# A change to a kernel

A Trainium2 kernel in Tile. Each change is traced through the code before it is run; then its result is given, and at the end why.

## The inputs

From the reference program:

~~~python
D_MODEL = 1024
BATCH = 1
SEQ = 512
DEPTH = 1
N_META = 16
A_HEADS = 4
A_DK = 64
A_DV = 2 * A_DK
B_HEADS = 4
B_DQ = 128
B_DC = 256
B_DV = 128
IDX_HEADS = 8
IDX_DIM = 64
IDX_TOPK_MAX = 256
REL_BUCKETS = 32
REL_MAX_DIST = 128
N_BIAS_HEADS = A_HEADS + B_HEADS
D_FF = 2816
Q_BLOCK = 128
EPS = 1e-6
A_SCALE = A_DK ** -0.5
B_SCALE = B_DC ** -0.5
IN_SIZES = (
    A_HEADS * 2 * A_DK,
    A_HEADS * 2 * A_DK,
    A_HEADS * A_DV,
    B_HEADS * B_DQ,
    B_DC,
    IDX_HEADS * IDX_DIM,
    IDX_DIM,
    IDX_HEADS,
)
N_IN = sum(IN_SIZES)
IN_SPLITS = [int(v) for v in np.cumsum(IN_SIZES)[:-1]]
D_MIX = A_HEADS * A_DV + B_HEADS * B_DV
kernel_name = 'hymba_diffattn_dsa_macaron'
_drawn_inputs = setup_inputs
def setup_inputs(seed: int = 0) -> dict:
    key = jax.random.key(seed)
    ks = jax.random.split(key, 32)
    f32 = jnp.float32
    def nrm(k, shape, scale):
        return jax.random.normal(k, shape, f32) * scale
    def gain(k, shape):
        return 1.0 + 0.02 * jax.random.normal(k, shape, f32)
    L = DEPTH
    return {
        'x': nrm(ks[0], (BATCH, SEQ, D_MODEL), 1.0),
        'meta_tokens': nrm(ks[1], (N_META, D_MODEL), 1.0),
        'rel_bias': nrm(ks[2], (REL_BUCKETS, N_BIAS_HEADS), 0.1),
        'ffn1_norm': gain(ks[3], (L, D_MODEL)),
        'ffn1_w_gate': nrm(ks[4], (L, D_MODEL, D_FF), D_MODEL ** -0.5),
        'ffn1_w_up': nrm(ks[5], (L, D_MODEL, D_FF), D_MODEL ** -0.5),
        'ffn1_w_down': nrm(ks[6], (L, D_FF, D_MODEL), D_FF ** -0.5),
        'mix_norm': gain(ks[7], (L, D_MODEL)),
        'w_in': nrm(ks[8], (L, D_MODEL, N_IN), D_MODEL ** -0.5),
        'a_q_norm': gain(ks[9], (L, A_DK)),
        'a_k_norm': gain(ks[10], (L, A_DK)),
        'a_lambda_q1': nrm(ks[11], (L, A_DK), 0.1),
        'a_lambda_k1': nrm(ks[12], (L, A_DK), 0.1),
        'a_lambda_q2': nrm(ks[13], (L, A_DK), 0.1),
        'a_lambda_k2': nrm(ks[14], (L, A_DK), 0.1),
        'a_subln': gain(ks[15], (L, A_DV)),
        'b_kv_norm': gain(ks[16], (L, B_DC)),
        'b_w_uk': nrm(ks[17], (L, B_HEADS, B_DQ, B_DC), B_DQ ** -0.5),
        'b_q_norm': gain(ks[18], (L, B_DC)),
        'b_w_uv': nrm(ks[19], (L, B_HEADS, B_DC, B_DV), B_DC ** -0.5),
        'w_out': nrm(ks[20], (L, D_MIX, D_MODEL), D_MIX ** -0.5),
        'ffn2_norm': gain(ks[21], (L, D_MODEL)),
        'ffn2_w_gate': nrm(ks[22], (L, D_MODEL, D_FF), D_MODEL ** -0.5),
        'ffn2_w_up': nrm(ks[23], (L, D_MODEL, D_FF), D_MODEL ** -0.5),
        'ffn2_w_down': nrm(ks[24], (L, D_FF, D_MODEL), D_FF ** -0.5),
    }
def setup_inputs(seed=0):
    import zlib
    import numpy as np
    out = dict(_drawn_inputs(seed))
    spreads = {}
    factors = {'ffn1_norm': 4.708,
     'mix_norm': 2.72,
     'a_q_norm': 5.233,
     'a_k_norm': 5.195,
     'a_lambda_k2': 3.114,
     'a_subln': 36.935,
     'b_kv_norm': 8.0,
     'b_q_norm': 8.0,
     'ffn2_norm': 22.063,
     'rel_bias': 5.934,
     'a_lambda_k1': 2.895}
    for name, (base, spread) in spreads.items():
        noise = np.random.default_rng([zlib.crc32(name.encode()), seed]).standard_normal(out[name].shape)
        drawn = base * np.exp(spread * noise) if base else spread * noise
        out[name] = __import__('jax').numpy.asarray(drawn.astype(out[name].dtype))
    for name, factor in factors.items():
        out[name] = (out[name] * factor).astype(out[name].dtype)
    return out
~~~

## The kernel

This version passes the check below. Parts that the changes do not touch are left out, as marked.

~~~python
import math
from contextlib import ExitStack, nullcontext
import numpy as np
import concourse.bass as bass
import concourse.tile as tile
from concourse import mybir
from concourse.act_sets import SETS
from concourse.masks import make_identity
from concourse._compat import with_exitstack
F32 = mybir.dt.float32
F32R = mybir.dt.float32r
AF = mybir.ActivationFunctionType
OP = mybir.AluOpType
AX = mybir.AxisListType
P = 128
D = 1024
KC = D // P
DFF = 2816
NF = DFF // P
SEQ = 512
META = 16
T = SEQ + META
NQ = SEQ // P
A_H = 4
DK = 64
B_H = 4
DC = 256
I_H = 8
I_D = 64
TOPK = min(256, SEQ // 4)
EPS = 1e-6
BIG = 1e30
BUCKETS = 32
MAX_DIST = 128
ETAB = T + P
LOG_EXP = [i for i, x in enumerate(SETS) if x.name == "natural_log_exp_and_others"][0]
LAM_INIT = 0.8 - 0.6 * math.exp(-0.3 * 0)
WSLOT = 4 * 264
PRM = {}
MARK = lambda label: None
O_QA, O_KA, O_VA, O_QB, O_CKV, O_IQ, O_IK, O_IW = 0, 512, 1024, 1536, 2048, 2304, 2816, 2880
G_F1, G_MIX, G_F2, G_SUB, G_BQ, G_AQ, G_AK, G_N = 0, 8, 16, 24, 25, 27, 28, 29
def f32(ap):
    return ap.bitcast(F32)
def kts(t):
    return META + P * (t + 1)
class Weights:
    def __init__(self, nc, pool, blocks):
        self.nc, self.pool, self.blocks = nc, pool, blocks
        self.raw, self.parts = {}, {}
        self.low = nc.vector
        self.limit = len(blocks)
        self.nload = self.nconv = self.nget = 0
    def load(self, parts=1):
        i = self.nload
        if i >= min(len(self.blocks), self.limit):
            return
        self.nload += 1
        b = self.blocks[i]
        t = self.pool.tile([P, WSLOT], F32, tag="raw", bufs=3, name=f"wr{i}")
        w = b.shape[1] // parts
        for x in range(parts):
            self.nc.sync.dma_start(t[:, x * w: (x + 1) * w], b[:, x * w: (x + 1) * w])
        self.raw[i] = t
    def conv(self, low=None, parts=1):
        i = self.nconv
        if i >= len(self.blocks):
            return
        while self.nload <= i:
            self.load()
        self.nconv += 1
        n = self.blocks[i].shape[1]
        r = self.raw.pop(i)
        hi = self.pool.tile([P, WSLOT], F32R, tag="whi", bufs=2, name=f"wh{i}")
        lo = self.pool.tile([P, WSLOT], F32R, tag="wlo", bufs=2, name=f"wl{i}")
        w = n // parts
        for x in range(parts):
            c = slice(x * w, (x + 1) * w)
            self.nc.scalar.activation(hi[:, c], r[:, c], AF.Copy)
            (low or self.low).tensor_sub(lo[:, c], r[:, c], f32(hi[:, c]))
        self.parts[i] = (hi, lo)
        self.load()
    def get(self, ahead=True):
        i = self.nget
        self.nget += 1
        while self.nconv <= i:
            self.conv()
        if ahead:
            while self.nconv <= i + 1 and self.nconv < len(self.blocks):
                self.conv()
        return self.parts.pop(i)
@with_exitstack
def layer(ctx: ExitStack, tc: tile.TileContext, xT, gcols, kvg, lamv, rel, onehot,
          w1g, w1u, w1d, w2g, w2u, w2d, win_t, win_n, win_c, uk, uv, wo, out):
    nc = tc.nc
    def at(name):
        o = PRM.get(name, 0)
        return tc.high_priority(offset=o) if o else nullcontext()
    def prm(name, d):
        return PRM.get(name, d)
    PE, V, A, G = nc.tensor, nc.vector, nc.scalar, nc.gpsimd
    pool = ctx.enter_context(tc.tile_pool(name="sb", bufs=1))
    wpool = ctx.enter_context(tc.tile_pool(name="wts", bufs=1))
    small = ctx.enter_context(tc.tile_pool(name="small", bufs=4))
    psum = ExitStack()
    def psum_pool(name):
        psum.close()
        return psum.enter_context(tc.tile_pool(name=name, bufs=1, space=bass.MemoryType.PSUM, reuse_waits="tile"))
    cur = [psum_pool("ps1")]
    dram = ctx.enter_context(tc.tile_pool(name="dram", bufs=1, space=bass.MemoryType.DRAM))
    def pa(name):
        return cur[0].tile([P, 2, 512], F32, tag="pa", bufs=3, name=name)
    def pb(name):
        return cur[0].tile([P, 512], F32, tag="pb", bufs=2, name=name)
    h0 = pool.tile([P, KC, T], F32, tag="h", name="h0")
    res = [h0]
    hg = pool.tile([P, 2 * KC * T], F32R, name="hg")
    hgh = hg[:, : KC * T].rearrange("p (c t) -> p c t", c=KC)
    hgl = hg[:, KC * T:].rearrange("p (c t) -> p c t", c=KC)
    AR = pool.tile([P, 2 * NF * T + 32], F32R, name="AR")
    FA = pool.tile([P, 6624], F32, name="FA")
    R = pool.tile([P, T], F32, name="R")
    sqr = pool.tile([P, 2, T], F32R, name="sqr")
    Rn = pool.tile([P, 5], F32, name="Rn")
    score_off = [0, 144, 144 + 272, 144 + 272 + 400]
    scores = [FA[:, score_off[t]: score_off[t] + kts(t)] for t in range(NQ)]
    sqs, vv = FA[:, 0:T], FA[:, T: 2 * T]
    TT = [FA[:, 1344 + i * T: 1344 + (i + 1) * T] for i in range(2)]
    tmp = [FA[:, 2400 + i * T: 2400 + (i + 1) * T] for i in range(6)]
    TB = [FA[:, 5568 + i * T: 5568 + (i + 1) * T] for i in range(2)]
# ... lines 131 to 148 left out
    ws = Weights(nc, wpool, blocks)
    gc = pool.tile([P, G_N], F32, name="gc")
    def log_exp_tables():
        ins = mybir.InstLoadActFuncSet(
            act_func_set_id=LOG_EXP, name=nc.get_next_instruction_name(),
            engine=mybir.EngineType.Activation, ins=[], outs=[])
        return tc.keep_in_program_order(A.add_instruction(ins))
# ... lines 156 to 164 left out
    ident = pool.tile([P, P], F32, name="ident")
    make_identity(nc, ident)
    onesr = pool.tile([P, P], F32R, name="onesr")
    epst = pool.tile([P, 1], F32, name="epst")
# ... lines 169 to 172 left out
    def rsqrt_start(o, ss, n):
        A.activation(o, ss, AF.Ln, scale=1.0 / n, bias=epst)
        A.activation(o, o, AF.Exp, scale=-0.5)
    def rsqrt_refine(o, ss, n, w):
        V.scalar_tensor_tensor(w, ss, n * EPS, o, op0=OP.add, op1=OP.mult)
        V.scalar_tensor_tensor(w, w, -0.5 / n, o, op0=OP.mult, op1=OP.mult)
        V.scalar_tensor_tensor(o, w, 1.5, o, op0=OP.add, op1=OP.mult)
    def rsqrt_small(ss, n):
        shp = [P, ss.shape[1]]
        y = small.tile(shp, F32, tag=f"ry{shp[1]}", bufs=2, name="ry")
        w = small.tile(shp, F32, tag=f"rw{shp[1]}", bufs=2, name="rw")
        rsqrt_start(y, ss, n)
        rsqrt_refine(y, ss, n, w)
        return y
    def halves(ap, n):
        return ap.rearrange("p (a b) -> p a b", a=2) if n > 512 else ap
    def split_h(m, goff, c0):
        g, h = gc[:, goff + m: goff + m + 1], res[0]
        A.activation(hgh[:, m, c0:], h[:, m, c0:], AF.Copy, scale=g)
        V.scalar_tensor_tensor(hgl[:, m, c0:], h[:, m, c0:], g, f32(hgh[:, m, c0:]),
                               op0=OP.mult, op1=OP.subtract)
    def square_h(m, c0, add):
        h = res[0]
        if m == 0:
            A.activation(sqs[:, c0:], h[:, m, c0:], AF.Square)
        else:
            t = TT[m % 2]
            A.activation(t[:, c0:], h[:, m, c0:], AF.Square)
            add.tensor_add(sqs[:, c0:], sqs[:, c0:], t[:, c0:])
    def rms_total(goff, c0):
        A.activation(sqr[:, 0, c0:], sqs[:, c0:], AF.Copy)
        V.tensor_sub(sqr[:, 1, c0:], sqs[:, c0:], f32(sqr[:, 0, c0:]))
        parts = [(0, T // 2), (T // 2, T)] if T - c0 > 512 else [(c0, T)]
        for a, b in parts:
            ps = pb("rms")[:, : b - a]
            for k in range(2):
                PE.matmul(ps, onesr, sqr[:, k, a:b], start=(k == 0), stop=(k == 1))
            rsqrt_start(R[:, a:b], ps, D)
            rsqrt_refine(R[:, a:b], ps, D, TT[0][:, a:b])
    kvgt = pool.tile([P, DC], F32, name="kvgt")
    lam = pool.tile([P, 1], F32, name="lam")
    gk = pool.tile([P, 1], F32, name="gk")
    gb = pool.tile([P, 2], F32, name="gb")
    gs = pool.tile([P, 1], F32, name="gs")
    dtab = dram.tile([I_H + 1, ETAB], F32, name="dtab")
    drep = dram.tile([I_H + 1, P, ETAB], F32, name="drep")
    oh = FA[:, 5568: 5568 + ETAB]
    rb = small.tile([BUCKETS + 1, I_H + 1], F32, tag="rb", bufs=1, name="rb")
# ... lines 221 to 225 left out
    G.dma_start(kvgt, bass.AP(tensor=kvg.tensor, offset=kvg.offset, ap=[[0, P], [1, DC]]))
    G.dma_start(lt, bass.AP(tensor=lamv.tensor, offset=lamv.offset, ap=[[0, P], [DK, 4], [1, DK]]))
    def mixer_constants():
        lsum = small.tile([P, 2], F32, tag="lsum", bufs=1, name="lsum")
        V.tensor_mul(lt[:, 0:2, :], lt[:, 0:2, :], lt[:, 2:4, :])
        V.reduce_sum(lsum, lt[:, 0:2, :], axis=AX.X)
        lexp = small.tile([P, 2], F32, tag="lexp", bufs=1, name="lexp")
        A.activation(lexp, lsum, AF.Exp)
        V.tensor_scalar(lam, lexp[:, 0:1], lexp[:, 1:2], LAM_INIT, op0=OP.subtract, op1=OP.add)
        V.tensor_scalar(gk, gc[:, G_AQ: G_AQ + 1], gc[:, G_AK: G_AK + 1], -(DK ** -0.5),
                        op0=OP.mult, op1=OP.mult)
        V.tensor_scalar_mul(gb, gc[:, G_BQ: G_BQ + 2], -(DC ** -0.5))
        V.tensor_scalar_mul(gs, gc[:, G_SUB: G_SUB + 1], 1.0 - LAM_INIT)
    def bias_table():
        ptab = pa("ptab")
        for i in range(2):
            PE.matmul(ptab[: I_H + 1, i, : ETAB // 2], rb,
                      oh[: BUCKETS + 1, i * (ETAB // 2): (i + 1) * (ETAB // 2)], start=True, stop=True)
        tabs = FA[:, 1344: 1344 + ETAB]
        A.activation(tabs[: I_H + 1, :].rearrange("p (a b) -> p a b", a=2), ptab[: I_H + 1, :, : ETAB // 2],
                     AF.Copy, scale=-1.0)
        G.dma_start(dtab, tabs[: I_H + 1, :])
        G.dma_start(drep, bass.AP(tensor=dtab.tensor, offset=dtab.offset,
                                  ap=[[ETAB, I_H + 1], [0, P], [1, ETAB]]))
    def load_bias(dst, hd):
        G.dma_start(dst, bass.AP(tensor=drep.tensor, offset=drep.offset + hd * P * ETAB + P - 1,
                                 ap=[[ETAB - 1, P], [1, T]]))
    def bias_win(tt, t):
        return tt[:, P * (NQ - 1 - t): T]
    ws.conv(parts=2)
# ... lines 256 to 267 left out
        def pv(ps):
            return ps[:, :, : T // 2] if n > 512 else ps[:, 0, :n]
        def mm(ps, wh, wl, nk, xh, xl, k0, ktot):
            wh = wh[:, : nk * P].rearrange("p (k m) -> p k m", k=nk)
            wl = wl[:, : nk * P].rearrange("p (k m) -> p k m", k=nk)
            for k in range(nk):
                kk = k0 + k
                for p_, (w, x) in enumerate(((wh, xh), (wh, xl), (wl, xh))):
                    for i, (a, b) in enumerate(cols):
                        PE.matmul(ps[:, i, : b - a], w[:, k, :], x[:, kk, a:b],
                                  start=(kk == 0 and p_ == 0), stop=(kk == ktot - 1 and p_ == 2))
# ... lines 279 to 305 left out
    hsave = dram.tile([P, KC, SEQ], F32, name="hsave")
    def post1(m):
        split_h(m, G_MIX, 0)
        square_h(m, 0, G)
        nc.sync.dma_start(hsave[:, m, :], h0[:, m, META:])
    MARK("ffn1")
    def after1():
        rms_total(G_F1, 0)
        with_tables.close()
# ... lines 315 to 318 left out
    SL = 4096
    slot = [AR[:, SL + i * 2080: SL + (i + 1) * 2080] for i in range(4)]
    kh, kl = [s[:, 0:T] for s in slot], [s[:, T: 2 * T] for s in slot]
    qh, ql = [s[:, 1056: 1568] for s in slot], [s[:, 1568: 2080] for s in slot]
    ikh, ikl = slot[3][:, 0:T], slot[3][:, T: 2 * T]
    qlh = [s[:, 0:1024].rearrange("p (c t) -> p c t", c=2) for s in slot]
    qll = [s[:, 1024:2048].rearrange("p (c t) -> p c t", c=2) for s in slot]
    VA = SL + 4 * 2080
    vah = AR[:, VA: VA + 2560].rearrange("p (j d) -> p j d", j=5)
    val = AR[:, VA + 2560: VA + 5120].rearrange("p (j d) -> p j d", j=5)
    CN = VA + 5120
    cnh = AR[:, CN: CN + 1280].rearrange("p (j d) -> p j d", j=5)
    cnl = AR[:, CN + 1280: CN + 2560].rearrange("p (j d) -> p j d", j=5)
    cth = AR[:, CN + 2560: CN + 3616].rearrange("p (c t) -> p c t", c=2)
    ctl = AR[:, CN + 3616: CN + 4672].rearrange("p (c t) -> p c t", c=2)
# ... lines 334 to 337 left out
    def tok(j):
        return (0, P) if j == 0 else (META + P * (j - 1), META + P * j)
    pe_q = []
    def fill(k):
        for _ in range(k):
            if pe_q:
                pe_q.pop(0)()
    def proj_t(ps, full, nfill=0):
        wh, wl = ws.get()
        wh = wh[:, :1024].rearrange("p (k m) -> p k m", k=KC)
        wl = wl[:, :1024].rearrange("p (k m) -> p k m", k=KC)
        cols = [(0, T // 2), (T // 2, T)] if full else [(META, T)]
        for k in range(KC):
            for p_, (w, x) in enumerate(((wh, hgh), (wh, hgl), (wl, hgh))):
                for i, (a, b) in enumerate(cols):
                    o = ps[:, i, : b - a] if full else ps[:, : b - a]
                    PE.matmul(o, w[:, k, :], x[:, k, a:b], start=(k == 0 and p_ == 0),
                              stop=(k == KC - 1 and p_ == 2))
            if nfill and k % nfill == nfill - 1:
                fill(1)
    def split_ps(hi, lo, src):
        A.activation(hi, src, AF.Copy)
        V.tensor_sub(lo, src, f32(hi))
    MARK("iq/ik")
    ws.low = G
    ws.limit = n_before_wo
# ... lines 364 to 366 left out
    wq = pool.tile([P, NQ, I_H], F32, name="wq")
    cau = TT[1]
    load_bias(cau, I_H)
    def natural(tiles, n, evac, nfill, mid=None):
        wn = [None, None]
        pts = {}
        for s in range(2):
# ... lines 374 to 378 left out
            for x, j in enumerate(tiles):
                if s == 0 and x % 2 == 0:
                    pts[x // 2] = pa("nat")
                ps = pts[x // 2][:, x % 2, :n]
                a, b = tok(j)
                for k in range(4):
                    kk = s * 4 + k
                    for p_, (w, xx) in enumerate(((wh, hgh), (wh, hgl), (wl, hgh))):
                        PE.matmul(ps, xx[:, kk, a:b], w[:, k, :], start=(kk == 0 and p_ == 0),
                                  stop=(kk == KC - 1 and p_ == 2))
                with at("nevac"):
                    if s == 1:
                        evac(x, j, ps)
                fill(nfill)
    def dots_unit(t, hd):
        c, b = hd // 2, 64 * (hd % 2)
        K = kts(t)
        parts = [(0, K)] if K <= 512 else [(0, K // 2), (K // 2, K)]
        for (u0, u1) in parts:
            ps = pb(f"dt{t}_{hd}")[:, : u1 - u0]
            with at("dotpe"):
                for p_, (l, r) in enumerate(((iqh, ikh), (iqh, ikl), (iql, ikh))):
                    PE.matmul(ps, l[c][b: b + 64, t * P: (t + 1) * P], r[b: b + 64, u0:u1],
                              start=(p_ == 0), stop=(p_ == 2))
            rl = tmp[hd % 2][:, u0:u1]
            with at("dota"):
                A.activation(rl, ps, AF.Relu, scale=I_D ** -0.5)
            sc = scores[t][:, u0:u1]
            with at("dotv"):
                if hd == 0:
                    V.scalar_tensor_tensor(sc, rl, wq[:, t, hd: hd + 1], bias_win(cau, t)[:, u0:u1],
                                           op0=OP.mult, op1=OP.add if t == 0 else OP.subtract)
                else:
                    V.scalar_tensor_tensor(sc, rl, wq[:, t, hd: hd + 1], sc, op0=OP.mult, op1=OP.add)
        if hd == I_H - 1:
            with tc.high_priority(offset=prm('topk', -1000)):
                if t == 0:
                    drop_lowest()
# ... lines 417 to 420 left out
    rlim = pool.tile([P, META], F32, name="rlim")
    G.memset(rlim, 3.3e38)
    G.affine_select(out=rlim, in_=rlim, pattern=[[-1, META]], compare_op=OP.is_ge, fill=-3.2e38,
                    base=META - TOPK, channel_multiplier=1)
    def drop_lowest():
        neg = small.tile([P, kts(0)], F32, tag="neg", bufs=1, name="neg")
        V.tensor_scalar_mul(neg, scores[0][:, ::-1], -1.0)
        for r in range(0, META, 8):
            m8 = small.tile([P, 8], F32, tag="m8", name="m8")
            V.max(m8, neg)
            V.tensor_tensor(m8, m8, rlim[:, r: r + 8], op=OP.min)
            V.match_replace(neg, m8, neg, -3e38)
        V.tensor_scalar(scores[0], neg[:, ::-1], -2e38, BIG, op0=OP.is_lt, op1=OP.mult)
    def topk_round(t):
        m8 = small.tile([P, 8], F32, tag="m8", name="m8")
        V.max(m8, scores[t])
        V.match_replace(scores[t], m8, scores[t], -3e38)
    def topk_mask(t):
        V.tensor_scalar(scores[t], scores[t], -2e38, BIG, op0=OP.is_gt, op1=OP.mult)
    css = small.tile([P, 5], F32, tag="css", bufs=1, name="css")
    craw = FA[:, 2400 + 2 * T: 2400 + 2 * T + 5 * DC].rearrange("p (j d) -> p j d", j=5)
    def ckv_evac(x, j, ps):
        rn = Rn[:, j: j + 1]
        if j > 0:
            V.tensor_scalar(wq[:, j - 1, :], ps[:, DC: DC + I_H], rn, rn, op0=OP.mult, op1=OP.mult)
            V.tensor_scalar_mul(wq[:, j - 1, :], wq[:, j - 1, :], I_H ** -0.5)
        A.activation(craw[:, j, :], ps[:, :DC], AF.Copy, scale=rn)
        sq = tmp[5][:, 0:DC]
        A.activation(sq, craw[:, j, :], AF.Square, accum_out=css[:, j: j + 1])
    def row_scales():
        rms_total(G_MIX, 0)
        pr = pb("rn")
        for j in range(5):
            a, b = tok(j)
            PE.transpose(pr[:, j * 32: (j + 1) * 32], R[:32, a:b], ident[:32, :32])
        V.tensor_copy(Rn, pr[:, : 160].rearrange("p (j c) -> p j c", j=5)[:, :, 0])
    def queue_dots(ts, hds):
        for t in ts:
            for hd in hds:
                pe_q.append(lambda t=t, hd=hd: dots_unit(t, hd))
    def ckv_norm():
        rc = rsqrt_small(css, DC)
        for j in range(5):
            V.scalar_tensor_tensor(craw[:, j, :], craw[:, j, :], rc[:, j: j + 1], kvgt,
                                   op0=OP.mult, op1=OP.mult)
        A.activation(cnh, craw, AF.Copy)
        V.tensor_sub(cnl, craw, f32(cnh))
    MARK("ckv")
    natural([1, 2, 3, 4, 0], DC + I_H, ckv_evac, 0, row_scales)
    load_bias(TT[0], 0)
    ps = pa("ik")
# ... lines 472 to 474 left out
    split_ps(ikh, ikl, tmp[0])
    dts = prm("dt", (3, 2, 1, 0))
    early = prm("early", 2)
    for c in range(4):
        ps = pa(f"iq{c}")[:, 0, :]
        proj_t(ps, False, prm("iqf", 1) if c > 1 else 0)
        split_ps(iqh[c], iql[c], ps)
        if c == 1:
            queue_dots(dts[:early], range(4))
    queue_dots(dts[:early], range(4, 8))
    queue_dots(dts[early:], range(8))
    if prm("ckvn", 0):
        ckv_norm()
    def ckv_finish():
        for c in range(2):
            transposes(lambda j, nr: craw[:nr, j, c * P: (c + 1) * P], cth[:, c, :], ctl[:, c, :], None)
    def transposes(src, dh, dl, gain, tiles=(0, 1, 2, 3, 4)):
        groups = [[0, 1, 2], [3, 4]] if 0 in tiles else [[1, 2, 3, 4]]
        pos = 0
        for g in groups:
            with at("hfpe"):
                pt = tr_bank()
                n = 0
                for j in g:
                    w = META if j == 0 else P
                    PE.transpose(pt[:, n: n + w], src(j, w), ident[:w, :w])
                    n += w
            if gain is None:
                split_ps(dh[:, pos: pos + n], dl[:, pos: pos + n], pt[:, :n])
            else:
                A.activation(dh[:, pos: pos + n], pt[:, :n], AF.Copy, scale=gain)
                V.scalar_tensor_tensor(dl[:, pos: pos + n], pt[:, :n], gain, f32(dh[:, pos: pos + n]),
                                       op0=OP.mult, op1=OP.subtract)
            pos += n
    tr_bank = lambda: pb("tr")
    kraw = craw
    kss = small.tile([P, 20], F32, tag="kss", bufs=1, name="kss")
    ncall = [0]
    def head_evac(x, j, ps):
        rn = Rn[:, j: j + 1]
        A.activation(kraw[:, x, :], ps, AF.Copy, scale=rn)
        sq = tmp[5][:, 0:DC]
        if ncall[0] in prm("cact", ()):
            for g in range(4):
                d = slice(g * DK, (g + 1) * DK)
                A.activation(sq[:, d], ps[:, d], AF.Square, scale=rn, accum_out=kss[:, 4 * x + g: 4 * x + g + 1])
        else:
            A.activation(sq, ps, AF.Square, scale=rn)
            V.reduce_sum(kss[:, 4 * x: 4 * x + 4], sq.rearrange("p (g d) -> p g d", g=4), axis=AX.X)
        ncall[0] += 1
    def heads_norm(nt):
        with at("hnorm"):
            rk = rsqrt_small(kss[:, : 4 * nt], DK)
            kv_ = kraw[:, :nt, :].rearrange("p j (g d) -> p (j g) d", g=4)
            V.tensor_mul(kv_, kv_, rk[:, :, None].to_broadcast([P, 4 * nt, DK]))
    def heads_finish(g, nt, dh, dl, gain):
        off = 0 if nt == 5 else 1
        for i in range(2):
            hd = 2 * g + i
            transposes(lambda j, nr: kraw[:nr, j - off, i * P: (i + 1) * P], dh[hd], dl[hd], gain,
                       (0, 1, 2, 3, 4) if nt == 5 else (1, 2, 3, 4))
    def va_evac(g):
        def f(x, j, ps):
            rn = Rn[:, j: j + 1]
            o = vah[:, j, g * DC: (g + 1) * DC]
            A.activation(o, ps, AF.Copy, scale=rn)
            V.scalar_tensor_tensor(val[:, j, g * DC: (g + 1) * DC], ps, rn, f32(o),
                                   op0=OP.mult, op1=OP.subtract)
        return f
    all5, q4 = [0, 1, 2, 3, 4], [1, 2, 3, 4]
    nf = prm("nf", (1, 1, 1))
    MARK("ka")
    if not prm("ckvn", 0):
        ckv_norm()
    natural(all5, DC, head_evac, nf[0], ckv_finish)
    heads_norm(5)
    MARK("qa")
    natural(q4, DC, head_evac, nf[1], lambda: heads_finish(0, 5, kh, kl, gk))
    heads_norm(4)
    MARK("va")
    natural(all5, DC, va_evac(0), nf[2], lambda: heads_finish(0, 4, qh, ql, None))
    while pe_q:
        fill(1)
    MARK("att")
    h2 = pool.tile([P, KC * T], F32R, tag="h", name="h2")
    aTh, aTl = [[x[:, i * 2048: (i + 1) * 2048].rearrange("p (c t) -> p c t", c=4) for x in (h2, hg)]
                for i in range(2)]
    MB = CN + 4672
    aMh = [AR[:META, MB: MB + 512], hg[:META, 4096:4608]]
    aMl = [AR[:META, MB + 512: MB + 1024], hg[:META, 4608:5120]]
    olh, oll = (hg[:, 5120 + i * 1024: 6144 + i * 1024].rearrange("p (c t) -> p c t", c=2) for i in range(2))
    pp2 = psum_pool("ps2")
    def bank(tag, bufs):
        return pp2.tile([P, 512], F32, tag=tag, bufs=bufs, name=f"p_{tag}")
    tr_bank = lambda: bank("ch", 2)
    uku, uvu, buf = [], [], {}
    units = []
    for kind, hd in prm('order', ((0, 0), (0, 1), (0, 2), (1, 0), (0, 3), (1, 1), (1, 2), (1, 3))):
        units += [(kind, hd, t) for t in range(NQ)]
    n = len(units)
    st = {}
    wab = [None, None]
    def nat_tile(x, j, evac, mid=None):
        if x == 0:
            for s_ in range(2):
                wab[s_] = [w[:, : 4 * DC].rearrange("p (k m) -> p k m", k=4) for w in ws.get(ahead=False)]
        ps = bank("ch", 2)[:, :DC]
        a, b = tok(j)
        with at("fpe"):
            for kk in range(KC):
                wh, wl = wab[kk // 4]
                for p_, (w, xx) in enumerate(((wh, hgh), (wh, hgl), (wl, hgh))):
                    PE.matmul(ps, xx[:, kk, a:b], w[:, kk % 4, :], start=(kk == 0 and p_ == 0),
                              stop=(kk == KC - 1 and p_ == 2))
        if mid is not None:
            mid()
        with at("fev"):
            evac(x, j, ps)
        if j == 4 and prm("pre", 1):
            with at("fconv"):
                ws.conv()
                if ws.nconv < n_before_wo - 6:
                    ws.conv()
    def q_b(c):
        ps = bank("ch", 2)
        with at("qb"):
            proj_t(ps, False)
        with at("qbe"):
            split_ps(qbh[c], qbl[c], ps)
    fillers = []
    for x, j in enumerate(all5):
        fillers.append(lambda x=x, j=j: nat_tile(x, j, head_evac))
    fillers.append(lambda: heads_norm(5))
    for x, j in enumerate(q4):
        fillers.append(lambda x=x, j=j: nat_tile(x, j, head_evac, (lambda: heads_finish(1, 5, kh, kl, gk)) if x == 0 else None))
    fillers.append(lambda: heads_norm(4))
    for x, j in enumerate(all5):
        fillers.append(lambda x=x, j=j: nat_tile(x, j, va_evac(1), (lambda: heads_finish(1, 4, qh, ql, None)) if x == 0 else None))
    for c in range(4):
        fillers.append(lambda c=c: q_b(c))
    bsel = [0, 0, 0, 1, 0, 1, 0, 1]
    need = {}
    nfill_done = [0]
    def fill_to(k):
        while nfill_done[0] < k and fillers:
            nfill_done[0] += 1
            fillers.pop(0)()
    def bias_of(i):
        return bias_win(TT[(i // 4) % 2], units[i][2])
    def u_mask(i):
        kind, hd, t = units[i]
        if kind == 1:
            with at("mask"):
                G.tensor_add(TB[i % 2][:, : kts(t)], bias_of(i), scores[t])
    def u_scores(i):
        kind, hd, t = units[i]
        K = kts(t)
        if t == 2 and i + 2 < n:
            load_bias(TT[(i // 4 + 1) % 2], units[i + 2][1] + A_H * units[i + 2][0])
        big = K > 512
        parts = [(0, K // 2), (K // 2, K)] if big else [(0, K)]
        views = []
        for m in range(2 if kind == 0 else 1):
            for x, (a, b) in enumerate(parts):
                ps = bank("s", 4)
                o = ps[:, : b - a]
                views.append((m, a, b, o))
                with at("scores"):
                    if kind == 0:
                        r0 = 64 * m
                        for p_, (l, r) in enumerate(((qh, kh), (qh, kl), (ql, kh))):
                            PE.matmul(o, l[hd][r0: r0 + 64, t * P: (t + 1) * P], r[hd][r0: r0 + 64, a:b],
                                      start=(p_ == 0), stop=(p_ == 2))
                    else:
                        for c in range(2):
                            for p_, (l, r) in enumerate(((qlh, cth), (qlh, ctl), (qll, cth))):
                                PE.matmul(o, l[hd][:, c, t * P: (t + 1) * P], r[:, c, a:b],
                                          start=(c == 0 and p_ == 0), stop=(c == 1 and p_ == 2))
        st[i] = views
    def u_soft(i):
        kind, hd, t = units[i]
        K = kts(t)
        bt = bias_of(i) if kind == 0 else TB[i % 2][:, :K]
        pair = (tmp[0:2], TB)[i % 2] if i < 4 else tmp[(i % 3) * 2: (i % 3) * 2 + 2]
        sm = [(pair[m][:, :K], small.tile([P, 2], F32, tag=f"mn{m}", name="mn"))
              for m in range(2 if kind == 0 else 1)]
        for m, a, b, o in st[i]:
            s, mn = sm[m]
            with at("softv"):
                V.tensor_tensor_reduce(out=s[:, a:b], in0=o, in1=bt[:, a:b], scale=1.0,
                                       scalar=3e38 if a == 0 else mn[:, 0:1], op0=OP.add, op1=OP.min,
                                       accum_out=mn[:, 0:1] if a == 0 else mn[:, 1:2])
        sm = [(s, mn[:, 1:2] if K > 512 else mn[:, 0:1]) for s, mn in sm]
        sums = small.tile([P, 2], F32, tag="sums", name="sums")
        for m, (s, mn) in enumerate(sm):
            with at("softa"):
                A.activation(s, s, AF.Exp, scale=-1.0, bias=mn, accum_out=sums[:, m: m + 1])
        st[i] = (sm, sums)
    def u_norm(i):
        kind = units[i][0]
        sm, sums = st[i]
        nm = len(sm)
        rs = small.tile([P, 2], F32, tag="rs", name="rs")
        s0 = sm[0][0]
        with at("norm"):
            V.reciprocal(rs[:, :nm], sums[:, :nm])
        with at("norm"):
            if kind == 0:
                s1 = sm[1][0]
                if i in prm("gact", ()):
                    V.tensor_mul(rs[:, 1:2], rs[:, 1:2], lam)
                    A.activation(s1, s1, AF.Copy, scale=rs[:, 1:2])
                else:
                    V.tensor_scalar(s1, s1, rs[:, 1:2], lam, op0=OP.mult, op1=OP.mult)
                V.scalar_tensor_tensor(s0, s0, rs[:, 0:1], s1, op0=OP.mult, op1=OP.subtract)
            elif i in prm("hact", ()):
                A.activation(s0, s0, AF.Copy, scale=rs[:, 0:1])
            else:
                V.tensor_scalar_mul(s0, s0, rs[:, 0:1])
    def u_trans(i):
        t, b = units[i][2], bsel[i // 4]
        s0 = st[i][0][0][0]
        pt = bank("tr", 2)
        with at("trans"):
            for c in range(t + 1):
                PE.transpose(pt[:, c * P: (c + 1) * P], s0[:, META + c * P: META + (c + 1) * P], ident)
            pm = pt[:META, (t + 1) * P: (t + 2) * P] if t < NQ - 1 else bank("tr", 2)[:META, :P]
            PE.transpose(pm, s0[:, :META], ident)
        pc = pt[:, : (t + 1) * P].rearrange("p (c q) -> p c q", c=t + 1)
        st[i] = (pc, pm)
    def u_high(i):
        t, b = units[i][2], bsel[i // 4]
        pc, pm = st[i]
        q = slice(t * P, (t + 1) * P)
        with at("high"):
            A.activation(aTh[b][:, : t + 1, q], pc, AF.Copy)
            A.activation(aMh[b][:, q], pm, AF.Copy)
    def u_low(i):
        t, b = units[i][2], bsel[i // 4]
        pc, pm = st.pop(i)
        q = slice(t * P, (t + 1) * P)
        with at("low"):
            V.tensor_sub(aTl[b][:, : t + 1, q], pc, f32(aTh[b][:, : t + 1, q]))
            V.tensor_sub(aMl[b][:, q], pm, f32(aMh[b][:, q]))
    def values(o, vh, vl, d0, b):
        seq = []
        for v, a in ((vh, aMh[b]), (vh, aMl[b]), (vl, aMh[b])):
            seq.append((o, v[:META, 0, d0: d0 + P], a))
        for c in range(NQ):
            for v, a in ((vh, aTh[b]), (vh, aTl[b]), (vl, aTh[b])):
                seq.append((o[:, c * P:], v[:, c + 1, d0: d0 + P], a[:, c, c * P:]))
        with at("val"):
            for x, (oo, l, r) in enumerate(seq):
                PE.matmul(oo, l, r, start=(x == 0), stop=(x == len(seq) - 1))
    def head_a(hd, b):
        o = bank("ch", 2)
        vv_ = buf["vv"] if hd > 0 else FA[:, 5568:]
        sq, ov, y = vv_[:, :SEQ], vv_[:, SEQ: 2 * SEQ], R[:, :SEQ]
        values(o, vah, val, hd * P, b)
        yield
        if hd in prm("fold", ()):
            with at("ca1"):
                A.activation(ov, o, AF.Copy)
                G.tensor_mul(sq, ov, ov)
                A.activation(sqr[:, 0, :SEQ], sq, AF.Copy)
                G.tensor_sub(sqr[:, 1, :SEQ], sq, f32(sqr[:, 0, :SEQ]))
            yield
            ms = bank("ch", 2)
            for k in range(2):
                PE.matmul(ms, onesr, sqr[:, k, :SEQ], start=(k == 0), stop=(k == 1))
            yield
            with at("ca2"):
                rsqrt_start(y, ms, P)
            yield
            yield
            with at("ca3"):
                rsqrt_refine(y, ms, P, sq)
                V.scalar_tensor_tensor(y, ov, gs, y, op0=OP.mult, op1=OP.mult)
        else:
            with at("ca1"):
                A.activation(sq, o, AF.Square)
                A.activation(ov, o, AF.Copy)
            yield
            ms = bank("ch", 2)
            with at("ca2p"):
                for t in range(NQ):
                    PE.matmul(ms[:, t: t + 1], sq[:, t * P: (t + 1) * P], f32(onesr[:, 0:1]), start=True, stop=True)
            yield
            ya = small.tile([P, NQ], F32, tag="ray", bufs=2, name="ray")
            wa = small.tile([P, NQ], F32, tag="raw", bufs=2, name="raw")
            with at("ca2"):
                rsqrt_start(ya, ms[:, :NQ], P)
            yield
            with at("ca3"):
                rsqrt_refine(ya, ms[:, :NQ], P, wa)
            yield
            yt = bank("ch", 2)
            with at("ca3p"):
                PE.transpose(yt[:NQ, :P], ya, ident)
            ys = small.tile([NQ, P], F32, tag="ys", bufs=2, name="ys")
            with at("ca3a"):
                A.activation(ys, yt[:NQ, :P], AF.Copy)
            yield
            yb = bank("ch", 2)
            with at("ca3b"):
                for t in range(NQ):
                    PE.matmul(yb[:, t * P: (t + 1) * P], ident[:NQ, t: t + 1].to_broadcast([NQ, P]), ys,
                              start=True, stop=True)
            yield
            with at("ca3v"):
                V.scalar_tensor_tensor(y, ov, gs, yb, op0=OP.mult, op1=OP.mult)
        yield
        yield
        while hd not in qdone:
            yield
        with at("ca4"):
            A.activation(oh_[hd], y, AF.Copy)
        yield
        yield
        with at("ca5"):
            V.tensor_sub(ol_[hd], y, f32(oh_[hd]))
        yield
    def head_b(hd, b):
        for c in range(2):
            ol = bank("ch", 2)
            values(ol, cnh, cnl, c * P, b)
            yield
            with at("cb1"):
                A.activation(olh[:, c, :], ol, AF.Copy)
                V.tensor_sub(oll[:, c, :], ol, f32(olh[:, c, :]))
            yield
        o = bank("ch", 2)
        uvh, uvl = uvu
        for c in range(2):
            for p_, (l, r) in enumerate(((uvh, olh), (uvh, oll), (uvl, olh))):
                PE.matmul(o, l[:, hd, c, :], r[:, c, :], start=(c == 0 and p_ == 0),
                          stop=(c == 1 and p_ == 2))
        yield
        with at("cb2"):
            A.activation(oh_[4 + hd], o, AF.Copy)
            V.tensor_sub(ol_[4 + hd], o, f32(oh_[4 + hd]))
        yield
    def q_latent(hd):
        ukh, ukl = uku
        qlraw = buf["ql"][:, :1024].rearrange("p (t c) -> p t c", t=NQ)
        ss = small.tile([P, NQ], F32, tag="qss", name="qss")
        src = []
        e = hd in prm("eact", ())
        for t in range(NQ):
            if t % 2 == 0:
                pq = bank("ch", 2).rearrange("p (b c) -> p b c", b=2)
            with at("qpe"):
                for p_, (l, r) in enumerate(((qbh, ukh), (qbh, ukl), (qbl, ukh))):
                    PE.matmul(pq[:, t % 2, :], l[hd][:, t * P: (t + 1) * P], r[:, hd, :],
                              start=(p_ == 0), stop=(p_ == 2))
            if e:
                src.append(pq[:, t % 2, :])
            else:
                with at("qa1"):
                    A.activation(qlraw[:, t, :], pq[:, t % 2, :], AF.Copy, scale=Rn[:, t + 1: t + 2])
        qdone.add(hd)
        yield
        y = small.tile([P, NQ], F32, tag="rqy", bufs=2, name="rqy")
        w = small.tile([P, NQ], F32, tag="rqw", bufs=2, name="rqw")
        with at("qa2"):
            for t in range(NQ):
                if e:
                    A.activation(buf["sq"][:, :DC], src[t], AF.Square, scale=Rn[:, t + 1: t + 2],
                                 accum_out=ss[:, t: t + 1])
                else:
                    A.activation(buf["sq"][:, :DC], qlraw[:, t, :], AF.Square, accum_out=ss[:, t: t + 1])
            rsqrt_start(y, ss, DC)
        yield
        with at("qv"):
            rsqrt_refine(y, ss, DC, w)
            if e:
                V.tensor_mul(y, y, Rn[:, 1:])
                for t in range(NQ):
                    A.activation(qlraw[:, t, :], src[t], AF.Copy, scale=y[:, t: t + 1])
            else:
                for t in range(NQ):
                    V.tensor_scalar_mul(qlraw[:, t, :], qlraw[:, t, :], y[:, t: t + 1])
        yield
        for c in range(2):
            pt = bank("ch", 2)
            with at("qt"):
                for t in range(NQ):
                    PE.transpose(pt[:, t * P: (t + 1) * P], qlraw[:, t, c * P: (c + 1) * P], ident)
            g = gb[:, c: c + 1]
            with at("qe"):
                A.activation(qlh[hd][:, c, :], pt, AF.Copy, scale=g)
                V.scalar_tensor_tensor(qll[hd][:, c, :], pt, g, f32(qlh[hd][:, c, :]),
                                       op0=OP.mult, op1=OP.subtract)
            if c == 0:
                yield
        qready.add(hd)
    chains, qchains = [], []
    qdone, qready = set(), set()
    def advance(gs_, k=99):
        for g in list(gs_)[:k]:
            if next(g, 1) == 1:
                gs_.remove(g)
    L1, L2, L3, LS = (prm(k, d) for k, d in (("L1", 1), ("L2", 2), ("L3", 2), ("LS", 1)))
    for j in range(LS):
        u_mask(j)
        u_scores(j)
    def score_step(i):
        kind, hd, t = units[i]
        while kind == 1 and hd not in qready:
            advance(qchains, 1)
        u_scores(i)
    steps = dict(
        n=lambda i: u_norm(i - L1) if 0 <= i - L1 < n else None,
        c=lambda i: advance(chains),
        t=lambda i: u_trans(i - L2) if 0 <= i - L2 < n else None,
        s=lambda i: u_soft(i) if i < n else None,
        q=lambda i: advance(qchains, 1),
        h=lambda i: u_high(i - L2) if 0 <= i - L2 < n else None,
        l=lambda i: u_low(i - L3) if 0 <= i - L3 < n else None,
        m=lambda i: u_mask(i + LS) if i + LS < n else None,
        S=lambda i: score_step(i + LS) if i + LS < n else None,
    )
    QS = prm("QS", 7)
    i = 0
    while i < n or chains or qchains or st:
        for k in prm("loop", "nctsqhclmS"):
            steps[k](i)
        if 0 <= i - L3 < n and units[i - L3][2] == NQ - 1:
            kind, hd, t = units[i - L3]
            chains.append((head_a, head_b)[kind](hd, bsel[(i - L3) // 4]))
            next(chains[-1])
        if i == QS:
            fill_to(99)
            for x, w in ((uku, ws.get(ahead=False)), (uvu, ws.get(ahead=False))):
                x += list(w)
            uku[:] = [w[:, :1024].rearrange("p (h c) -> p h c", h=B_H) for w in uku]
            uvu[:] = [w[:, :1024].rearrange("p (h c d) -> p h c d", h=B_H, c=2) for w in uvu]
            for x in ("ql", "vv", "sq"):
                buf[x] = wpool.tile([P, WSLOT], F32, tag="raw", bufs=3, name=f"buf_{x}")
        for hd in range(A_H):
            if i == max(QS + prm("qd", 2) * hd, units.index((0, hd, NQ - 1))):
                qchains.append(q_latent(hd))
        fill_to(max(12 if i >= 3 else 0, prm("fill", tuple(range(3, 40, 3)))[i] if i < 12 else 99))
        if i == n - 1:
            ws.limit = len(blocks)
            ws.conv(V)
        i += 1
    h3 = pool.tile([P, KC, T], F32, tag="h", name="h3")
    res[0] = h3
    for m in range(KC):
        nc.sync.dma_start(h3[:, m, META:], hsave[:, m, :])
    cur[0] = psum_pool("ps3")
    MARK("wo")
    for m in range(KC):
        ps = pb(f"wo{m}")
        wh, wl = ws.get()
        wh = wh[:, :1024].rearrange("p (k m) -> p k m", k=KC)
        wl = wl[:, :1024].rearrange("p (k m) -> p k m", k=KC)
        for k in range(KC):
            for p_, (w, x) in enumerate(((wh, oh_), (wh, ol_), (wl, oh_))):
                PE.matmul(ps, w[:, k, :], x[k], start=(k == 0 and p_ == 0), stop=(k == KC - 1 and p_ == 2))
        V.tensor_add(h3[:, m, META:], ps, h3[:, m, META:])
        split_h(m, G_F2, META)
        square_h(m, META, G)
    with_tables.close()
    def store(m):
        nc.sync.dma_start(out[m], h3[:, m, META:])
    MARK("ffn2")
    ws.low = V
    ffn(None, META, lambda: rms_total(G_F2, META), store)
    psum.close()
def _bucket_onehot():
    e = np.arange(ETAB)
    n = np.maximum(T - 1 - e, 0)
    exact = BUCKETS // 2
    nf = np.maximum(n, 1).astype(np.float32)
    large = exact + (np.log(nf / np.float32(exact)) / np.float32(math.log(MAX_DIST / exact))
                     * np.float32(BUCKETS - exact)).astype(np.int32)
    b = np.where(n < exact, n, np.minimum(large, BUCKETS - 1))
    b = np.where(e > T - 1, BUCKETS, b)
    return (np.arange(BUCKETS + 1)[:, None] == b[None, :]).astype(np.float32)
def _lhs_blocks(w):
    k, n = w.shape
    return np.ascontiguousarray(w.reshape(k // P, P, n // P, P).transpose(2, 1, 0, 3).reshape(n // P, P, k))
def _rhs_halves(w):
    n = w.shape[1]
    return w.reshape(2, 4, P, n).transpose(0, 2, 1, 3).reshape(2, P, 4 * n)
def arrays_of(inputs):
# ... lines 963 to 966 left out
    cols = [a["ffn1_norm"][0].reshape(KC, P).T, a["mix_norm"][0].reshape(KC, P).T,
            a["ffn2_norm"][0].reshape(KC, P).T, a["a_subln"][0][:, None],
            a["b_q_norm"][0].reshape(2, P).T, np.tile(a["a_q_norm"][0], 2)[:, None],
            np.tile(a["a_k_norm"][0], 2)[:, None]]
# ... lines 971 to 982 left out
    f["win_t"] = np.concatenate([_lhs_blocks(np.concatenate([ik, ik], axis=1)), _lhs_blocks(iq),
                                 _lhs_blocks(w[:, O_QB: O_CKV])], axis=0)
    groups = [w[:, o + i * DC: o + (i + 1) * DC] for i, o in ((0, O_KA), (0, O_QA), (0, O_VA), (1, O_KA), (1, O_QA), (1, O_VA))]
    f["win_n"] = np.ascontiguousarray(np.stack([_rhs_halves(g) for g in groups]))
    f["win_c"] = np.ascontiguousarray(_rhs_halves(np.concatenate([w[:, O_CKV: O_IQ], w[:, O_IW:]], axis=1)))
    f["uk"] = np.ascontiguousarray(a["b_w_uk"][0].transpose(1, 0, 2).reshape(P, B_H * DC))
    f["uv"] = np.ascontiguousarray(a["b_w_uv"][0].reshape(B_H, 2, P, P).transpose(2, 0, 1, 3).reshape(P, 1024))
    f["wo"] = _lhs_blocks(a["w_out"][0])
    return f
_INS = ["xT", "gcols", "kvg", "lamv", "rel", "onehot", "w1g", "w1u", "w1d", "w2g", "w2u", "w2d",
        "win_t", "win_n", "win_c", "uk", "uv", "wo"]
def kernel(**inputs):
# ... lines 995 to 998 left out
    args = [nc.dram_tensor(n, arrays[n].shape, mybir.dt.from_np(arrays[n].dtype), kind="ExternalInput").ap()
            for n in _INS]
    out = nc.dram_tensor("out_0_dram", (KC, P, SEQ), F32, kind="ExternalOutput").ap()
# ... lines 1002 to 1004 left out
    o = r.results[0]["out_0_dram"]
    return np.ascontiguousarray(o.reshape(D, SEQ).T)[None]
~~~

## The check

Each version is built for the chip and then run in the instruction-level simulator with its race detector on. The run must end, and the outputs must be finite and agree with the reference within bounds. A version can fail by a data race, a semaphore race, a deadlock, NaN or inf, wrong values, a read of memory that it has not written, or a refusal by the build. The simulator fills memory that was never written with NaN and refuses most reads of bytes that still belong to an earlier tile. Tile gives a tile its slot at its first write; tiles of one tag take their slots in the order in which the code first writes them, while other ready work may be reordered; a deadlock over slots is found when the kernel is built.

## Change 1, to the kernel above

~~~diff
--- before.py
+++ after.py
@@ -564,9 +564,11 @@
     aMl = [AR[:META, MB + 512: MB + 1024], hg[:META, 4608:5120]]
     olh, oll = (hg[:, 5120 + i * 1024: 6144 + i * 1024].rearrange("p (c t) -> p c t", c=2) for i in range(2))
     pp2 = psum_pool("ps2")
-    def bank(tag, bufs):
+    nbank = dict(zip(("s", "tr", "ch", "fl"), prm("banks", (4, 2, 2, 0))))
+    def bank(tag):
+        bufs = nbank[tag]
         return pp2.tile([P, 512], F32, tag=tag, bufs=bufs, name=f"p_{tag}")
-    tr_bank = lambda: bank("ch", 2)
+    tr_bank = lambda: bank(prm("trb", "ch"))
     uku, uvu, buf = [], [], {}
     units = []
     for kind, hd in prm('order', ((0, 0), (0, 1), (0, 2), (1, 0), (0, 3), (1, 1), (1, 2), (1, 3))):
@@ -578,7 +580,7 @@
         if x == 0:
             for s_ in range(2):
                 wab[s_] = [w[:, : 4 * DC].rearrange("p (k m) -> p k m", k=4) for w in ws.get(ahead=False)]
-        ps = bank("ch", 2)[:, :DC]
+        ps = bank("fl" if nbank["fl"] else "ch")[:, :DC]
         a, b = tok(j)
         with at("fpe"):
             for kk in range(KC):
@@ -592,11 +594,12 @@
             evac(x, j, ps)
         if j == 4 and prm("pre", 1):
             with at("fconv"):
-                ws.conv()
+                lows = [V if x else G for x in prm("flow", (0, 0))]
+                ws.conv(lows[0])
                 if ws.nconv < n_before_wo - 6:
-                    ws.conv()
+                    ws.conv(lows[1])
     def q_b(c):
-        ps = bank("ch", 2)
+        ps = bank("fl" if nbank["fl"] else "ch")
         with at("qb"):
             proj_t(ps, False)
         with at("qbe"):
@@ -632,13 +635,20 @@
         if t == 2 and i + 2 < n:
             load_bias(TT[(i // 4 + 1) % 2], units[i + 2][1] + A_H * units[i + 2][0])
         big = K > 512
-        parts = [(0, K // 2), (K // 2, K)] if big else [(0, K)]
-        views = []
+        parts = [(META, K), (0, META)] if big else [(0, K)]
+        views, ps = [], None
         for m in range(2 if kind == 0 else 1):
             for x, (a, b) in enumerate(parts):
-                ps = bank("s", 4)
-                o = ps[:, : b - a]
-                views.append((m, a, b, o))
+                if x == 1:
+                    if m == 0:
+                        pm = bank("s")
+                    o = pm[:, m * META: (m + 1) * META]
+                elif m == 1 and 2 * K <= 512:
+                    o = ps[:, K: 2 * K]
+                else:
+                    ps = bank("s")
+                    o = ps[:, : b - a]
+                views.append((m, x, a, b, o))
                 with at("scores"):
                     if kind == 0:
                         r0 = 64 * m
@@ -658,12 +668,12 @@
         pair = (tmp[0:2], TB)[i % 2] if i < 4 else tmp[(i % 3) * 2: (i % 3) * 2 + 2]
         sm = [(pair[m][:, :K], small.tile([P, 2], F32, tag=f"mn{m}", name="mn"))
               for m in range(2 if kind == 0 else 1)]
-        for m, a, b, o in st[i]:
+        for m, x, a, b, o in st[i]:
             s, mn = sm[m]
             with at("softv"):
                 V.tensor_tensor_reduce(out=s[:, a:b], in0=o, in1=bt[:, a:b], scale=1.0,
-                                       scalar=3e38 if a == 0 else mn[:, 0:1], op0=OP.add, op1=OP.min,
-                                       accum_out=mn[:, 0:1] if a == 0 else mn[:, 1:2])
+                                       scalar=3e38 if x == 0 else mn[:, 0:1], op0=OP.add, op1=OP.min,
+                                       accum_out=mn[:, x: x + 1])
         sm = [(s, mn[:, 1:2] if K > 512 else mn[:, 0:1]) for s, mn in sm]
         sums = small.tile([P, 2], F32, tag="sums", name="sums")
         for m, (s, mn) in enumerate(sm):
@@ -694,11 +704,11 @@
     def u_trans(i):
         t, b = units[i][2], bsel[i // 4]
         s0 = st[i][0][0][0]
-        pt = bank("tr", 2)
+        pt = bank("tr")
         with at("trans"):
             for c in range(t + 1):
                 PE.transpose(pt[:, c * P: (c + 1) * P], s0[:, META + c * P: META + (c + 1) * P], ident)
-            pm = pt[:META, (t + 1) * P: (t + 2) * P] if t < NQ - 1 else bank("tr", 2)[:META, :P]
+            pm = pt[:META, (t + 1) * P: (t + 2) * P] if t < NQ - 1 else bank(prm("pmb", "tr"))[:META, :P]
             PE.transpose(pm, s0[:, :META], ident)
         pc = pt[:, : (t + 1) * P].rearrange("p (c q) -> p c q", c=t + 1)
         st[i] = (pc, pm)
@@ -727,7 +737,7 @@
             for x, (oo, l, r) in enumerate(seq):
                 PE.matmul(oo, l, r, start=(x == 0), stop=(x == len(seq) - 1))
     def head_a(hd, b):
-        o = bank("ch", 2)
+        o = bank("ch")
         vv_ = buf["vv"] if hd > 0 else FA[:, 5568:]
         sq, ov, y = vv_[:, :SEQ], vv_[:, SEQ: 2 * SEQ], R[:, :SEQ]
         values(o, vah, val, hd * P, b)
@@ -739,7 +749,7 @@
                 A.activation(sqr[:, 0, :SEQ], sq, AF.Copy)
                 G.tensor_sub(sqr[:, 1, :SEQ], sq, f32(sqr[:, 0, :SEQ]))
             yield
-            ms = bank("ch", 2)
+            ms = bank("ch")
             for k in range(2):
                 PE.matmul(ms, onesr, sqr[:, k, :SEQ], start=(k == 0), stop=(k == 1))
             yield
@@ -755,7 +765,7 @@
                 A.activation(sq, o, AF.Square)
                 A.activation(ov, o, AF.Copy)
             yield
-            ms = bank("ch", 2)
+            ms = bank("ch")
             with at("ca2p"):
                 for t in range(NQ):
                     PE.matmul(ms[:, t: t + 1], sq[:, t * P: (t + 1) * P], f32(onesr[:, 0:1]), start=True, stop=True)
@@ -768,14 +778,14 @@
             with at("ca3"):
                 rsqrt_refine(ya, ms[:, :NQ], P, wa)
             yield
-            yt = bank("ch", 2)
+            yt = bank("ch")
             with at("ca3p"):
                 PE.transpose(yt[:NQ, :P], ya, ident)
             ys = small.tile([NQ, P], F32, tag="ys", bufs=2, name="ys")
             with at("ca3a"):
                 A.activation(ys, yt[:NQ, :P], AF.Copy)
             yield
-            yb = bank("ch", 2)
+            yb = bank("ch")
             with at("ca3b"):
                 for t in range(NQ):
                     PE.matmul(yb[:, t * P: (t + 1) * P], ident[:NQ, t: t + 1].to_broadcast([NQ, P]), ys,
@@ -796,14 +806,14 @@
         yield
     def head_b(hd, b):
         for c in range(2):
-            ol = bank("ch", 2)
+            ol = bank("ch")
             values(ol, cnh, cnl, c * P, b)
             yield
             with at("cb1"):
                 A.activation(olh[:, c, :], ol, AF.Copy)
                 V.tensor_sub(oll[:, c, :], ol, f32(olh[:, c, :]))
             yield
-        o = bank("ch", 2)
+        o = bank("ch")
         uvh, uvl = uvu
         for c in range(2):
             for p_, (l, r) in enumerate(((uvh, olh), (uvh, oll), (uvl, olh))):
@@ -822,7 +832,7 @@
         e = hd in prm("eact", ())
         for t in range(NQ):
             if t % 2 == 0:
-                pq = bank("ch", 2).rearrange("p (b c) -> p b c", b=2)
+                pq = bank("ch").rearrange("p (b c) -> p b c", b=2)
             with at("qpe"):
                 for p_, (l, r) in enumerate(((qbh, ukh), (qbh, ukl), (qbl, ukh))):
                     PE.matmul(pq[:, t % 2, :], l[hd][:, t * P: (t + 1) * P], r[:, hd, :],
@@ -856,7 +866,7 @@
                     V.tensor_scalar_mul(qlraw[:, t, :], qlraw[:, t, :], y[:, t: t + 1])
         yield
         for c in range(2):
-            pt = bank("ch", 2)
+            pt = bank("ch")
             with at("qt"):
                 for t in range(NQ):
                     PE.transpose(pt[:, t * P: (t + 1) * P], qlraw[:, t, c * P: (c + 1) * P], ident)
~~~

### Trace

1. The diff, hunk by hunk.
- `bank(tag)` takes its slot count from `nbank`: s=4, tr=2, ch=2, fl=0. `tr_bank` defaults to "ch".
- `nat_tile` and `q_b`: `bank("fl" if nbank["fl"] else "ch")`.
- `nat_tile`: `ws.conv(lows[0])`, `ws.conv(lows[1])`, with `lows` built from `prm("flow", (0, 0))`.
- `u_scores`: new split `[(META, K), (0, META)]` for K > 512; both maps share one "s" tile when `2 * K <= 512`; both meta parts share tile `pm`; views gain `x`.
- `u_soft`: the seed and `accum_out` are chosen by `x`, not by `a`.
- `u_trans`, `head_a`, `head_b`, `q_latent`: renamed `bank` calls on "tr" and "ch".

2. Do the pool counts move? 4 + 2 + 2 = 8 banks of [128, 512] fp32, as before. `nbank["fl"]` is 0, so the expression yields "ch" and no tile with `bufs=0` is made. `prm("pmb", "tr")` gives "tr". The allocation order on "ch" and "tr" is unchanged.

3. The weight conversion. `lows = [G, G]`. Previously `(low or self.low)` resolved to `ws.low = G`, set right after the mark "iq/ik" and reset to V only at "ffn2". Same engine, and `lo`, `r`, `hi` are all SBUF tiles. The comprehension's `x` is local to it; `evac(x, j, ps)` comes earlier in any case. Closed.

4. Shapes in `u_scores`. `kts(t)` = 144, 272, 400, 528.
- t=0: 2K = 288 ≤ 512. m=0 writes `ps[:, :144]`; m=1 writes `ps[:, 144:288]` of the same tile.
- t=1: 544 > 512, so two tiles. t=2: 800, two tiles.
- t=3, kind 0: m=0,x=0 takes tile A, columns 0:512 (keys 16:528); m=0,x=1 takes `pm`, columns 0:16; m=1,x=0 takes tile B, 0:512; m=1,x=1 writes `pm[:, 16:32]`. Three tiles against four before.
- t=3, kind 1: tile A and `pm[:, 0:16]`.
Every output fits one 512-column bank, and `r[hd][..., 16:528]` lies inside T = 528. `pm` is assigned at m=0 before its use at m=1.

5. `u_soft` at t=3. x=0: `scalar=3e38`, `accum_out=mn[:, 0:1]`, writes `s[:, 16:528]`. x=1: seeded from `mn[:, 0:1]`, writes `mn[:, 1:2]` and `s[:, 0:16]`. The final pick `mn[:, 1:2] if K > 512` holds the minimum over all 528 keys. For t<3 only x=0 exists and `mn[:, 0:1]` is both written and read. `bt[:, a:b]` uses the same key range as `o`. All of `s[:, :K]` is written before the Exp. The arithmetic holds.

6. Does a second `start=True` in a shared bank damage the first group? The Trainium skill, page "PSUM — Partial Sum Buffer", states that the first matmul of a group clears the written-bits of the whole bank on the quadrants it writes, but leaves the data. At t=0 the m=0 group (p_ = 0, 1, 2) is issued whole before m=1's `start=(p_ == 0)`. TensorE matmuls start and finish in queue order, and the first writes of m=1 touch a tile that m=0 already owns. With m=0 complete, its sums survive the clear, and no later matmul accumulates on columns 0:144. In `pm`, the m=0 group on 0:16 likewise closes before the m=1 group on 16:32. If the scheduler interleaved the two groups the sums would be wrong, but both groups write one bank of one tile, where Tile keeps TensorE instructions in queue order, and they are traced in order. This is not the fault.

7. Slots of "s". In the loop string "nctsqhclmS", `s` (u_soft(i)) precedes `S` (u_scores(i+1)). Per unit the tiles are 1, 2, 2, 3 for kind 0 and 1, 1, 1, 2 for kind 1; never more than the 4 slots, and the readers of unit i are traced before the writers of unit i+1. First writes at t=3 run A, `pm`, B, then `pm` again; `pm` stays live until its last VectorE read, needing three slots at once. No cycle forms.

8. Which part of the PE array writes each view? The lines:
`r0 = 64 * m`
`PE.matmul(o, l[hd][r0: r0 + 64, t * P: (t + 1) * P], r[hd][r0: r0 + 64, a:b], ...)`
For m=0 both operands start at partition 0 with 64 rows; for m=1 they start at partition 64. The Trainium skill, page "TensorE: Matmul & The Clock Gate", states that the row tile of a matmul follows the start partition of its operands, and that matmuls in different row groups run concurrently, starting a few nanoseconds apart. So m=0 and m=1 are different row tiles. The stationary slice has 128 columns, so both write all 128 output partitions, all four quadrants.

9. Were the two row tiles kept apart before? Yes: `ps = bank("s", 4)` ran inside both loops, so each (m, part) had its own tile, and two live tiles occupy different banks. The new branch `elif m == 1 and 2 * K <= 512: o = ps[:, K: 2 * K]` removes that separation at t=0.

10. Does anything order the two writers? In unit 0, (kind 0, hd 0, t 0), issued by `for j in range(LS): u_mask(j); u_scores(j)`, the TensorE stream is three matmuls at rows 0:64 into columns 0:144, then at once three at rows 64:128 into columns 144:288 of the same bank. The column ranges are disjoint but lie in one bank of one tile, and between two TensorE instructions Tile's dependency there is queue order without a wait; the operands of m=1 are rows 64:128 of the same `qh`, `kh`, `kl`, `ql` slices, so no new wait falls between them. Between two TensorE instructions that write one tile, Tile's dependency gives queue order only. The Trainium skill, page "PSUM — Partial Sum Buffer", states that different row tiles must not access one bank at the same time, that software has to synchronise them, and that two such writes into one bank and quadrant raise the collision error from four fp32 columns upward. Here the last m=0 matmul and the first m=1 matmul write 144 columns each, adjacent in the queue, with no semaphore. That is an unordered pair of writes to one PSUM bank.

11. The `pm` tile at t=3, kind 0, has the same form: row tile 0 writes columns 0:16, row tile 64 writes 16:32. Between them lies only the tile-B group, itself in row tile 64, which may wait for a slot but carries no wait on the m=0 meta group. It is a second instance, first met at unit 3.

12. Kind 1 units contract over 128 partitions (`l[hd][:, c, ...]`) and have only m=0, so each of their tiles has a single row tile. VectorE reads of `ps[:, :144]` while TensorE writes 144:288 are serialised by Tile's bank tracking between two engines. Those close.

13. Weighing. Shapes, minima, slots and written-bits are sound. The fault is step 10: two row tiles writing one "s" bank without a semaphore, in the first attention unit and again for every kind 0 head at t=0, whatever the schedule. Step 11 follows later. Whether the build itself catches the pair cannot be told from the printed lines. The forecast is a PSUM bank conflict reported as a data race.

Verdict before the run: it fails with a data race (chance of passing: 17 in 100).

### Result

The version failed with a data race.

~~~text
PsumBankConflict: PSUM bank conflict (core 0): PE WRITE(p_s_5283) and the earlier PE WRITE(p_s_5283) both use PSUM bank 0, partitions 0-31, and nothing orders them: the earlier instruction is PE instruction #3934 and engine PE is only synchronized with PE instructions through #3931. PSUM collision: two Tensor Engine matmuls from different row tiles (stationary operands at SBUF partitions 0 and 64, tiling mode 64x128) write the same PSUM bank quadrant (partitions 0-127 and 0-127) without ordering. The PE array runs different row tiles of one tiling mode concurrently; on trn2 this is NRT error 1004 (PSUM_COLLISION) at 4 or more fp32 columns per matmul and silently wrong sums at 1-2 columns.
Prior Instruction I-5286 :  PE Matmult out=[dt.float32@p_s_5283_set:[[512, 128], [1, 144]]] in=[dt.float32r@AR_71_set+4096:[[23264, 64], [1, 144]], dt.float32r@AR_71_set+5664:[[23264, 64], [1, 128]]] start_tensor_calc=False stop_tensor_calc=True tile_size=(64, 128) tile_position=(0, 0) 
Current Instruction I-5287 :  PE Matmult out=[dt.float32@p_s_5283_set+144:[[512, 128], [1, 144]]] in=[dt.float32r@AR_71_set+1492992:[[23264, 64], [1, 144]], dt.float32r@AR_71_set+1494048:[[23264, 64], [1, 128]]] start_tensor_calc=True stop_tensor_calc=False tile_size=(64, 128) tile_position=(64, 0) 
~~~

## Trying a fix

Steps 10 and 11 found it. PE instruction I-5286, tile_position (0, 0), and I-5287, tile_position (64, 0), write p_s_5283 at columns 0 and 144, synchronized only through #3931. Both the `ps[:, K: 2 * K]` and shared `pm` lines need a separate tile for each `m`.

~~~diff
--- before.py
+++ after.py
@@ -637,16 +637,9 @@
         big = K > 512
         parts = [(META, K), (0, META)] if big else [(0, K)]
-        views, ps = [], None
+        views = []
         for m in range(2 if kind == 0 else 1):
             for x, (a, b) in enumerate(parts):
-                if x == 1:
-                    if m == 0:
-                        pm = bank("s")
-                    o = pm[:, m * META: (m + 1) * META]
-                elif m == 1 and 2 * K <= 512:
-                    o = ps[:, K: 2 * K]
-                else:
-                    ps = bank("s")
-                    o = ps[:, : b - a]
+                ps = bank("s")
+                o = ps[:, : b - a]
                 views.append((m, x, a, b, o))
                 with at("scores"):
~~~

Each map and part now has its own bank, so row tiles 0 and 64 never share a live one. The 512 and 16 key split, the `x` seed and the `nbank` table stay. A kind 0 unit at t=3 takes four "s" tiles, exactly the four slots, as the passing version did; its readers are traced before the next unit's writers, so no deadlock is expected. The remaining risk is a second fault hidden behind the first, perhaps in the new key split. Chance of passing: 93 in 100.

The patched version passed the check.

The run confirms that a bank for each map and part removes the reported conflict, and that four "s" tiles at t=3 fit the four slots; the patched version was not run on a chip. It cures the fault by separate banks, with no wait written into the code. It gives up the packing of both maps in one tile but keeps the new key split and `nbank`. No run tested the `pm` hunk alone.

## Why change 1 failed

The deciding rule is in the message and in the page "PSUM — Partial Sum Buffer" of the Trainium skill, cited at step 10: different row tiles of one tiling mode must not write one bank and quadrant without software ordering, here with disjoint columns. Before the change, `ps = bank("s", 4)` inside both loops protected these lines. The fault is real on trn2: each matmul writes 144 columns, more than 4, for which the message gives error 1004.

The trace in hindsight. The forecast was right. Step 10 decided it, on the row tiles of step 8 and the lost separation of step 9. The doubt in step 13 is settled: the build let the pair through and the race detector reported it. The `pm` fault of step 11 was never reported by a run, and the patched version no longer has it. Step 6 took m=0 as complete when m=1 starts, which queue order does not give across row tiles: the message says that nothing orders the two instructions. Their stop and start flags agree with step 6 that the groups are issued one after the other, but for the reported pair only.

To carry over. When a change packs several matmul outputs into one PSUM tile, compare the start partitions of their operands. Matmuls from different row tiles of one tiling mode, here partitions 0 and 64, that write the same quadrant need separate banks, a wait or an explicit drain, even when their columns are disjoint.
